# A change to a kernel

A Trainium2 kernel in Tile. Each change is traced through the code before it is run; then its result is given, and at the end why.

## The inputs

From the reference program:

~~~python
D_MODEL = 1024
BATCH = 1
SEQ = 1024
DEPTH = 2
POOL_WINDOWS = (2, 4, 8, 16)
N_POOL_GROUPS = 4
POOL_GROUP_DIM = D_MODEL // 16
POOL_WIDTH = N_POOL_GROUPS * POOL_GROUP_DIM
HEAD_DIM = 64
N_Q_HEADS = D_MODEL // 128
N_KV_HEADS = 2
GROUP = N_Q_HEADS // N_KV_HEADS
Q_WIDTH = N_Q_HEADS * HEAD_DIM
KV_WIDTH = N_KV_HEADS * HEAD_DIM
WINDOW = 128
ROT_DIM = HEAD_DIM // 4
ROPE_THETA = 500000.0
CONV_WIDTH = D_MODEL // 4
CONV_K = 3
N_BRANCHES = 3
IN_WIDTH = POOL_WIDTH + Q_WIDTH + 2 * KV_WIDTH + 3 * CONV_WIDTH + N_BRANCHES * D_MODEL
D_FF = ((8 * D_MODEL // 3 + 127) // 128) * 128
FFN_K = 3
ALPHA = (2 * DEPTH) ** 0.25
BETA = (8 * DEPTH) ** -0.25
LN_EPS = 1e-5
MASK_VALUE = -1e30
kernel_name = "hybrid_pool_swa_shortconv_deepnorm"
_drawn_inputs = setup_inputs
def setup_inputs(seed: int = 0) -> dict:
    key = jax.random.key(seed)
    ks = jax.random.split(key, 20)
    nrm = lambda k, shape, scale: jax.random.normal(k, shape, jnp.float32) * scale
    x = nrm(ks[0], (BATCH, SEQ, D_MODEL), 1.0)
    offset = jax.random.randint(ks[1], (BATCH, 1), 0, 1024, dtype=jnp.int32)
    positions = offset + jnp.arange(SEQ, dtype=jnp.int32)[None, :]
    return {
        "x": x,
        "positions": positions,
        "w_in": nrm(ks[2], (DEPTH, D_MODEL, IN_WIDTH), D_MODEL ** -0.5),
        "w_pool": nrm(ks[3], (DEPTH, N_POOL_GROUPS, POOL_GROUP_DIM, POOL_GROUP_DIM), POOL_GROUP_DIM ** -0.5),
        "pool_scale": 1.0 + nrm(ks[4], (DEPTH, POOL_WIDTH), 0.1),
        "attn_sinks": nrm(ks[5], (DEPTH, N_Q_HEADS), 0.5),
        "conv_w": nrm(ks[6], (DEPTH, CONV_K, CONV_WIDTH), CONV_K ** -0.5),
        "w_branch_a": nrm(ks[7], (DEPTH, POOL_WIDTH, D_MODEL), POOL_WIDTH ** -0.5),
        "w_branch_b": nrm(ks[8], (DEPTH, Q_WIDTH, D_MODEL), Q_WIDTH ** -0.5),
        "w_branch_c": nrm(ks[9], (DEPTH, CONV_WIDTH, D_MODEL), CONV_WIDTH ** -0.5),
        "w_o": nrm(ks[10], (DEPTH, D_MODEL, D_MODEL), BETA * D_MODEL ** -0.5),
        "ln1_g": 1.0 + nrm(ks[11], (DEPTH, D_MODEL), 0.02),
        "ln1_b": nrm(ks[12], (DEPTH, D_MODEL), 0.02),
        "w_up": nrm(ks[13], (DEPTH, D_MODEL, 2 * D_FF), D_MODEL ** -0.5),
        "ffn_conv_w": nrm(ks[14], (DEPTH, FFN_K, 2 * D_FF), FFN_K ** -0.5),
        "w_down": nrm(ks[15], (DEPTH, D_FF, D_MODEL), BETA * D_FF ** -0.5),
        "ln2_g": 1.0 + nrm(ks[16], (DEPTH, D_MODEL), 0.02),
        "ln2_b": nrm(ks[17], (DEPTH, D_MODEL), 0.02),
    }
def setup_inputs(seed=0):
    import zlib
    import numpy as np
    out = dict(_drawn_inputs(seed))
    spreads = {}
    factors = {'attn_sinks': 163.298, 'w_branch_b': 2.807}
    for name, (base, spread) in spreads.items():
        noise = np.random.default_rng([zlib.crc32(name.encode()), seed]).standard_normal(out[name].shape)
        drawn = base * np.exp(spread * noise) if base else spread * noise
        out[name] = __import__('jax').numpy.asarray(drawn.astype(out[name].dtype))
    for name, factor in factors.items():
        out[name] = (out[name] * factor).astype(out[name].dtype)
    return out
~~~

## The kernel

This version passes the check below. Parts that the changes do not touch are left out, as marked.

~~~python
import itertools
import math
from contextlib import ExitStack
import numpy as np
import concourse.bass as bass
import concourse.tile as tile
from concourse import mybir
from concourse.masks import make_identity
F32 = mybir.dt.float32
F32R = mybir.dt.float32r
I32 = mybir.dt.int32
AF = mybir.ActivationFunctionType
ALU = mybir.AluOpType
AX = mybir.AxisListType
P = 128
S = 1024
D = 1024
DEPTH = 2
HALF = 512
NKP = 4
D_FF = 2816
NFF = D_FF // P
NBLK = S // P
NJ = NFF // 2
LATE = 8
STATIONARY = ("A11", "A12", "S2", "S1", "S3", "S4", "A22")
WINDOWS = (2, 4, 8, 16)
ALPHA = (2 * DEPTH) ** 0.25
LN_EPS = 1e-5
MASK_VALUE = -1e30
SCALE = 64 ** -0.5
C_CONV, C_PSC, C_FFN = 0, 6, 8
NPAR = 8 + 3 * 2 * NFF
K_COR, K_INVW, K_LAST, K_INVF = 0, 32, 34, 36
NCST = 37
WARM = 20
MAGIC = 1.5 * 2.0 ** 23
# ... lines 38 to 46 left out
class Trunk:
    def __init__(self, ctx, tc, ins, out):
        self.tc, self.nc, self.ins, self.out = tc, tc.nc, ins, out
        pool = lambda name, bufs, **kw: ctx.enter_context(tc.tile_pool(name=name, bufs=bufs, **kw))
        self.cp = pool("consts", 1)
        self.sb = pool("sb", 1)
        self.ps = pool("ps", 1, space=bass.MemoryType.PSUM)
        self.dram = pool("dram", 1, space=bass.MemoryType.DRAM)
        self.n = 0
    BUFS = {"X": 14, "t": 6, "s": 3, "pt": 3, "q": 1, "ql": 1, "ws": 3, "w": 6}
    def name(self, tag):
        self.n += 1
        return f"{tag}_{self.n}"
    def new(self, shape, dtype, tag):
        return self.sb.tile(shape, dtype, tag=tag, name=self.name(tag), bufs=self.BUFS[tag])
    def small(self, cols, tag, bufs=4):
        return self.sb.tile([P, cols], F32, tag=tag, name=self.name(tag), bufs=bufs)
    def bank(self):
        return self.ps.tile([P, HALF], F32, tag="b", name=self.name("b"), bufs=8)
    def split(self, hi, lo, src, e_hi="scalar", e_lo="vector"):
        if e_hi == "scalar":
            self.nc.scalar.copy(hi, src)
        else:
            self.nc.vector.tensor_copy(hi, src)
        eng = self.nc.gpsimd if e_lo == "gpsimd" else self.nc.vector
        return eng.tensor_tensor(lo, src, hi.bitcast(F32), op=ALU.subtract)
    def weight(self, src, cols=1024, parts=1):
        st = self.new([P, 1024], F32, "ws")
        hi = self.new([P, 1024], F32R, "w")
        lo = self.new([P, 1024], F32R, "w")
# ... lines 77 to 80 left out
        return hi, lo
    def product(self, out, pairs, start=True, stop=True, more=False):
        n = len(pairs)
        for i, (wh, wl, xh, xl) in enumerate(pairs):
            self.nc.tensor.matmul(out, wh, xh, start=start and i == 0, stop=False, skip_group_check=more)
            self.nc.tensor.matmul(out, wh, xl, start=False, stop=False, skip_group_check=more)
            self.nc.tensor.matmul(out, wl, xh, start=False, stop=stop and i == n - 1, skip_group_check=more)
    def urgent(self):
        return self.tc.high_priority(offset=900)
    def pending(self, n=1):
        for _ in range(min(n, len(self.pend))):
            self.pend.pop(0)()
    def constants(self):
        nc, cp = self.nc, self.cp
        self.mask = self.new([P, 256], F32, "q")
        nc.gpsimd.memset(self.mask, 0.0)
        nc.gpsimd.affine_select(out=self.mask[:], in_=self.mask[:], pattern=[[1, 256]],
                                compare_op=ALU.is_gt, fill=MASK_VALUE, base=0, channel_multiplier=-1)
        nc.gpsimd.affine_select(out=self.mask[:], in_=self.mask[:], pattern=[[-1, 256]],
                                compare_op=ALU.is_ge, fill=MASK_VALUE, base=P, channel_multiplier=1)
        self.mask_r = cp.tile([P, 2, 256], F32R, name="mask_r")
        for i in range(2):
            nc.vector.tensor_copy(self.mask_r[:, i, :], self.mask[:])
        self.ident_r = cp.tile([P, P], F32R, name="ident_r")
        nc.vector.tensor_copy(self.ident_r[:], self.ident[:])
        self.cst = cp.tile([P, NCST], F32, name="cst")
        nc.scalar.dma_start(self.cst[:], self.ins["cst"])
        self.eps = cp.tile([P, 1], F32, name="eps")
        nc.vector.memset(self.eps, LN_EPS)
        self.hpi = cp.tile([P, 1], F32, name="hpi")
        nc.vector.memset(self.hpi, math.pi / 2)
    def parameters(self):
        self.par, self.sink = [], []
        for l in range(DEPTH):
            par = self.cp.tile([P, NPAR], F32, name=f"par{l}")
            self.nc.sync.dma_start(par[:], self.ins["par"][l])
            sink = self.cp.tile([P, 2, 8], F32, name=f"sink{l}")
            self.nc.sync.dma_start(sink[:, 0, :], self.ins["sinks"][l:l + 1, :].partition_broadcast(P))
            self.nc.vector.tensor_scalar(sink[:, 1, :], sink[:, 0, :], -1.0, None, op0=ALU.mult)
            self.par.append(par)
            self.sink.append(sink)
    def rope_tables(self):
        nc = self.nc
        pos = self.new([P, 64], I32, "q")
        src = self.ins["positions"].rearrange("o (c j) -> (o c) j", j=64)
        for f in range(8):
            nc.scalar.dma_start(pos[f * 16:(f + 1) * 16, :], src)
        work = self.new([P, 5, 64], F32, "ql")
        ang, turns, tab = work[:, 0, :], work[:, 1, :], work[:, 2:5, :]
        nc.vector.tensor_copy(ang, pos[:])
        nc.vector.tensor_scalar(ang, ang, self.cst[:, K_INVF:K_INVF + 1], None, op0=ALU.mult)
        nc.vector.tensor_scalar(turns, ang, 1.0 / (2 * math.pi), MAGIC, op0=ALU.mult, op1=ALU.add)
        nc.vector.tensor_scalar(turns, turns, MAGIC, None, op0=ALU.subtract)
        for c in two_pi_parts():
            nc.vector.scalar_tensor_tensor(ang, turns, -c, ang, op0=ALU.mult, op1=ALU.add)
        pi = float(np.nextafter(np.float32(math.pi), np.float32(0)))
        nc.vector.tensor_scalar(ang, ang, pi, -pi, op0=ALU.min, op1=ALU.max)
        nc.scalar.activation(tab[:, 0, :], ang, AF.Abs)
        nc.scalar.activation(tab[:, 0, :], tab[:, 0, :], AF.Sin, scale=-1.0, bias=self.hpi[:])
        nc.scalar.activation(tab[:, 1, :], ang, AF.Sin)
        nc.vector.tensor_scalar(tab[:, 2, :], tab[:, 1, :], -1.0, None, op0=ALU.mult)
        rows = self.dram.tile([3, 8, S], F32, name="rope_rows")
        for i in range(3):
            nc.scalar.dma_start(rows[i].rearrange("f (c j) -> (f c) j", j=64), tab[:, i, :])
        cos = self.new([P, S], F32, "t")
        sin = self.new([P, S], F32, "t")
        nc.vector.memset(cos, 1.0)
        nc.vector.memset(sin, 0.0)
        for base in (0, 64):
            for half in range(2):
                lo = base + 8 * half
                nc.scalar.dma_start(cos[lo:lo + 8, :], rows[0])
                nc.scalar.dma_start(sin[lo:lo + 8, :], rows[2 - half])
        self.tables = self.dram.tile([2, P, S], F32, name="rope_tables")
        nc.scalar.dma_start(self.tables[0], cos[:])
        nc.scalar.dma_start(self.tables[1], sin[:])
    def new_blocks(self, names):
        for b in names:
            self.xc[b] = [self.new([P, 4, HALF], F32R, "X") for _ in range(2)]
    def first_loads(self):
        nc = self.nc
        self.xc = {}
        self.new_blocks(("B11", "B21"))
        w0 = self.new([P, 1024], F32, "ws")
        src = self.ins["w_in"][0, 0]
        def w(c, e_lo):
            nc.sync.dma_start(w0[:, c * HALF:(c + 1) * HALF], src[:, c * HALF:(c + 1) * HALF])
            return self.made(w0[:, c * HALF:(c + 1) * HALF], e_lo)
        f = {}
# ... lines 170 to 205 left out
    def stats(self, z, halves=(0, 1), st=None):
        st = st or self.sb.tile([P, 2, 6], F32, tag="st", name=self.name("st"), bufs=4)
        for c in halves:
            self.nc.vector.bn_stats(st[:, c, :], z[:, c * HALF:(c + 1) * HALF])
        return st
    def norm(self, z, g, b, last="gpsimd", st=None, then=None):
        nc = self.nc
        st = st or self.stats(z)
        mv = self.small(2, "mv")
        nc.vector.bn_aggr(mv[:], st[:])
        sd = self.small(1, "sd")
        nc.scalar.activation(sd[:], mv[:, 1:2], AF.Sqrt, bias=self.eps[:])
        r = self.small(1, "r")
        nc.vector.reciprocal(r[:], sd[:])
        ve = self.small(1, "ve")
        nc.vector.tensor_scalar(ve[:], mv[:, 1:2], LN_EPS, None, op0=ALU.add)
        nc.vector.scalar_tensor_tensor(ve[:], ve[:], r[:], r[:], op0=ALU.mult, op1=ALU.mult)
        nc.vector.tensor_scalar(ve[:], ve[:], -0.5, 1.5, op0=ALU.mult, op1=ALU.add)
        nc.vector.tensor_tensor(r[:], r[:], ve[:], op=ALU.mult)
        if last in ("halves", "shared"):
            nc.vector.scalar_tensor_tensor(z[:], z[:], mv[:, 0:1], g[:], op0=ALU.subtract, op1=ALU.mult)
            for c in range(2):
                cs = slice(c * HALF, (c + 1) * HALF)
                if c and last == "shared":
                    nc.scalar.mul(z[:, cs], z[:, cs], r[:])
                    nc.gpsimd.tensor_tensor(z[:, cs], z[:, cs], b[:, cs], op=ALU.add)
                else:
                    nc.vector.scalar_tensor_tensor(z[:, cs], z[:, cs], r[:], b[:, cs], op0=ALU.mult, op1=ALU.add)
                if then:
                    then(cs)
            return
        nc.vector.scalar_tensor_tensor(z[:], z[:], mv[:, 0:1], g[:], op0=ALU.subtract, op1=ALU.mult)
        nc.scalar.mul(z[:], z[:], r[:])
        getattr(nc, last).tensor_tensor(z[:], z[:], b[:], op=ALU.add)
    def turn(self, name, src, i):
        ps = self.bank()
        for k in range(4):
            self.nc.tensor.transpose(ps[:, k * P:(k + 1) * P], src[:, k * P:(k + 1) * P], self.ident[:])
        hi, lo = (x[:, :, i * P:(i + 1) * P] for x in self.xc[name])
        with self.tc.high_priority(offset=300):
            self.split(hi, lo, ps[:].rearrange("p (k c) -> p k c", c=P))
    def to_first(self, y, i, spill):
        if i == 0:
            self.new_blocks(("B11", "B21"))
        self.nc.scalar.dma_start(spill, y[:])
        self.turn("B11", y[:, :HALF], i)
        self.turn("B21", y[:, HALF:], i)
    def to_second(self, x, y, i, spill):
        nc = self.nc
        if i == 0:
            self.new_blocks(("T2", "T1", "T3", "T4", "B22"))
        nc.scalar.dma_start(spill, y[:])
        v = self.new([P, 2, HALF], F32, "w")
        w = self.new([P, 2, HALF], F32, "w")
        t1, t2, t3, t4 = v[:, 0, :], v[:, 1, :], w[:, 0, :], w[:, 1, :]
        with self.tc.high_priority(offset=300):
            nc.vector.tensor_tensor(t1, y[:, :HALF], x[:, :HALF], op=ALU.subtract)
            nc.gpsimd.tensor_tensor(t3, y[:, HALF:], y[:, :HALF], op=ALU.subtract)
            nc.vector.tensor_tensor(t2, y[:, HALF:], t1, op=ALU.subtract)
            nc.vector.tensor_tensor(t4, t2, x[:, HALF:], op=ALU.subtract)
        for name, s in (("T1", t1), ("T2", t2), ("B22", y[:, HALF:]), ("T3", t3), ("T4", t4)):
            self.turn(name, s, i)
    def gains(self, l, i, tag="t"):
        g = self.new([P, D], F32, tag)
        b = self.new([P, D], F32, tag)
        self.nc.sync.dma_start(g[:], self.ins["ln"][l, i, 0:1, :].partition_broadcast(P))
        self.nc.sync.dma_start(b[:], self.ins["ln"][l, i, 1:2, :].partition_broadcast(P))
        return g, b
    def rotate(self, c, cos, sin):
        nc = self.nc
        swp = self.new([P, S], F32, "pt")
        nc.scalar.copy(swp[:], c[:])
        for base in (0, 64):
            nc.scalar.dma_start(swp[base:base + 8, :], c[base + 8:base + 16, :])
            nc.scalar.dma_start(swp[base + 8:base + 16, :], c[base:base + 8, :])
        nc.vector.tensor_tensor(c[:], c[:], cos[:], op=ALU.mult)
        nc.vector.tensor_tensor(swp[:], swp[:], sin[:], op=ALU.mult)
        nc.vector.tensor_tensor(c[:], c[:], swp[:], op=ALU.add)
        return self.parts(swp, c)
    def parts(self, hi, c):
        hi, lo = hi[:].bitcast(F32R), c[:].bitcast(F32R)
        self.split(hi, lo, c[:], "scalar", "gpsimd")
        return hi, lo
    def windows(self, u, i):
        nc, cst = self.nc, self.cst
        ping = [self.new([P, S], F32, "pt") for _ in range(2)]
        cur, steps = u, 2 + 2 * i
        for s in range(steps):
            d = 1 << s
            nxt = ping[s % 2]
            c = cst[:, K_LAST + i:K_LAST + i + 1] if s == steps - 1 else 1.0
            nc.scalar.copy(nxt[:, :d], cur[:, :d])
            nc.vector.scalar_tensor_tensor(nxt[:, d:], cur[:, :S - d], c, cur[:, d:], op0=ALU.mult, op1=ALU.add)
            cur = nxt
        nc.vector.tensor_tensor(cur[:, :16], cur[:, :16], cst[:, K_COR + 16 * i:K_COR + 16 * i + 16], op=ALU.mult)
        nc.vector.scalar_tensor_tensor(u[:], cur[:], cst[:, K_INVW + i:K_INVW + i + 1], u[:],
                                       op0=ALU.mult, op1=ALU.subtract)
    def project(self, l, tables, first):
        nc = self.nc
        st = {}
        def kv(k, v):
            st["tab"] = tables()
            hi, lo = self.rotate(k, *st["tab"])
            for n in range(2):
                own, other = slice(64 * n, 64 * n + 64), slice(64 - 64 * n, P - 64 * n)
                self.store(1, self.kd[n, own], hi[own])
                self.store(1, self.kd[n, other], lo[own])
            def keys_first():
                for c in range(2):
                    pt = self.bank()
                    for i in range(4):
                        b = 4 * c + i
                        nc.tensor.transpose(pt[:, i * P:(i + 1) * P], v[:, b * P:(b + 1) * P], self.ident[:])
                    t = self.new([P, 2, HALF], F32, "pt")
                    t = t[:].bitcast(F32R)
                    self.split(t[:, 0], t[:, 1], pt[:])
                    self.store(1, self.vd[:, :, c * HALF:(c + 1) * HALF].rearrange("a p c -> p a c"), t)
            self.todo.append((self.pairs + 1, keys_first))
        def qq(i):
            def then(*c):
                for j in range(2):
                    for n, x in enumerate(self.rotate(c[j], *st["tab"])):
                        self.store(1, self.qd[:, :, n, 2 * i + j, :].rearrange("b c q -> c b q"),
                                   x.rearrange("c (b q) -> c b q", q=P))
            return then
        def gated_conv(i):
            def then(xc, gc):
                w = lambda k: self.par[l][:, C_CONV + 3 * i + k:C_CONV + 3 * i + k + 1]
                nc.vector.tensor_tensor(xc[:], xc[:], gc[:], op=ALU.mult)
                y = st["y", i] = self.new([P, S], F32, "pt")
                nc.scalar.mul(y[:], xc[:], w(2))
                for k in (1, 0):
                    d = 2 - k
                    nc.vector.scalar_tensor_tensor(y[:, d:], xc[:, :S - d], w(k), y[:, d:], op0=ALU.mult, op1=ALU.add)
            return then
        def operand(n, hi, c):
            for i, x in enumerate(self.parts(hi, c)):
                self.store(1, self.opd[n, :, i], x)
        def gate_b(*c):
            for i in range(2):
                nc.vector.tensor_tensor(c[i][:], c[i][:], st["y", i][:], op=ALU.mult)
                operand(i, st["y", i], c[i])
        def pooled(*c):
            for i in range(2):
                self.windows(c[i], i)
                def mapped(i=i):
                    wh, wl = self.weight(self.ins["w_pool"][l, i], P)
                    hi, lo = (self.new([P, S], F32R, "pt") for _ in range(2))
                    self.split(hi[:], lo[:], c[i][:], "scalar", "gpsimd")
                    for h in range(2):
                        cs = slice(h * HALF, (h + 1) * HALF)
                        po = self.bank()
                        self.product(po[:], [(wh[:, :P], wl[:, :P], hi[:, cs], lo[:, cs])])
                        nc.scalar.mul(c[i][:, cs], po[:], self.par[l][:, C_PSC + i:C_PSC + i + 1])
                    operand(2 + i, self.new([P, S], F32, "pt"), c[i])
                self.todo.append((self.pairs + 2 + i, mapped))
        def gate(n):
            def then(*c):
                for i in range(2):
                    nc.scalar.activation(c[i][:], c[i][:], AF.Sigmoid)
                    self.store(1, self.gates[2 * n + i], c[i][:])
            return then
        gates = [gate(n) for n in range(12)]
        thens = gates[:2] + [kv, qq(0), qq(1), gates[2], gated_conv(0), gated_conv(1), gate_b, gates[3], pooled] + gates[4:]
        made, second = first or (None, None)
        if second:
            self.pend.append(lambda: None)
            self.pend.append(lambda: (second(), self.rope_tables(), self.parameters()))
        self.run_pairs([self.pair([self.ins["w_in"][l, 2 * n + i] for i in range(2)], True, then,
                                  made if n == 0 else None) for n, then in enumerate(thens)])
    def queries(self, b, n):
        q = self.new([P, 2, 4, P], F32R, "t")
        for h in range(2):
            self.nc.gpsimd.dma_start(q[64 * h:64 * h + 64], self.qd[b, 64 * n:64 * n + 64])
        return q
    def scores(self, l, b, n):
        nc = self.nc
        qs = self.qs.pop((b, n))
        nk = 256 if b else P
        k0 = (b + 1) * P - nk
        p = self.new([P, 4, 256], F32, "s")
        m = self.small(4, "m")
        pss = []
        for jj in range(2):
            ps = self.bank()
            v = ps[:].rearrange("p (a b) -> p a b", a=2)[:, :, 0:nk]
            nc.tensor.matmul(v, self.ident_r[:], self.mask_r[:, :, 256 - nk:], start=True, stop=False,
                             skip_group_check=True)
            for j in range(2):
                for part in range(2):
                    nc.tensor.matmul(v[:, j], qs[:, part, 2 * jj + j, :], self.ks[:, n, k0:k0 + nk], start=False,
                                     stop=part == 1, skip_group_check=True)
            nc.vector.tensor_reduce(m[:, 2 * jj:2 * jj + 2], v, axis=AX.X, op=ALU.max)
            pss.append(v)
        sink, turned = (self.sink[l][:, i, 4 * n:4 * n + 4] for i in range(2))
        nc.vector.scalar_tensor_tensor(m[:], m[:], -SCALE, turned, op0=ALU.mult, op1=ALU.min)
# ... lines 402 to 404 left out
        for j in range(4):
            nc.scalar.activation(p[:, j, 0:nk], pss[j // 2][:, j % 2], AF.Exp, bias=m[:, j:j + 1], scale=SCALE,
                                 accum_out=den[:, j:j + 1])
        nc.scalar.activation(es[:], es[:], AF.Exp)
# ... lines 409 to 412 left out
        return p, nk
    def flip(self, b, p, nk):
        pairs = []
        for kb in range(nk // P):
# ... lines 417 to 423 left out
        return pairs
    def attend(self, b, n, pairs):
        own, cols = slice(64 * n, 64 * n + 64), slice(b % 4 * P, b % 4 * P + P)
        po = self.bank()
        self.product(po[:], [(self.vs[:, 0, blk * P:(blk + 1) * P], self.vs[:, 1, blk * P:(blk + 1) * P],
                              t[:, 0, :], t[:, 1, :]) for blk, t in pairs])
        hi, lo = (x[own, :, cols] for x in self.ob[b // 4])
        self.split(hi, lo, po[own, :].rearrange("p (a b) -> p a b", a=4))
    def gated(self, out, sig, pairs):
        ps = self.bank()
        self.product(ps[:], pairs)
        self.nc.vector.tensor_tensor(out, sig, ps[:], op=ALU.mult)
    def merge(self, l):
# ... lines 437 to 441 left out
        def weights(name, d):
            w[name, d] = self.weight(self.ins[name][l, d])
        self.ks, self.vs = big(), big()
        nc.gpsimd.dma_start(self.ks[:], self.kd.rearrange("n p c -> p n c"))
        self.qs = {steps[0]: self.queries(*steps[0])}
        oc = [big(), big()]
        for i in range(2):
            nc.gpsimd.dma_start(oc[i][:], self.opd[i])
        weights("w_ac", 0)
        self.qs[steps[1]] = self.queries(*steps[1])
        nc.gpsimd.dma_start(self.vs[:], self.vd.rearrange("n p c -> p n c"))
        self.flush(True)
        merged = [self.new([P, 2, S], F32, "X")]
        oa = [big(), big()]
        for i in range(2):
            nc.gpsimd.dma_start(oa[i][:], self.opd[2 + i])
        self.ob = [[self.new([P, 4, HALF], F32R, "X") for _ in range(2)]]
        merged += [self.new([P, 2, S], F32, "X") for _ in range(3)]
        self.ob.append([self.new([P, 4, HALF], F32R, "X") for _ in range(2)])
        m = lambda e: merged[e // 2][:, e % 2]
        def sig(n, cs=slice(0, S)):
            t = self.new([P, S], F32, "t")
            sync.dma_start(t[:, cs], self.gates[n][:, cs])
            return t
        def unit(a, e):
# ... lines 467 to 509 left out
    def output(self, l, merged):
        nc = self.nc
        self.xc = {}
        zs = [None] * 8
        for h in range(2):
# ... lines 515 to 519 left out
            for eh in range(2):
                groups = [(0, 1), (2, 3)] if h and eh else [(0, 1, 2, 3)]
                for group in groups:
                    acc = {}
                    for kp in range(NKP):
# ... lines 525 to 531 left out
                        for t in group:
# ... lines 533 to 535 left out
                            self.product(acc[t][:], [
                                (mt[kp][:, 0, k, ts], mt[kp][:, 1, k, ts], wh[:, k * HALF:(k + 1) * HALF],
                                 wl[:, k * HALF:(k + 1) * HALF]) for k in range(2)], kp == 0, kp == NKP - 1)
                        if (kp or eh) and group[0] == 0:
                            self.pending()
                    for t in group:
                        z = zs[4 * h + t][:, eh * HALF:(eh + 1) * HALF]
                        nc.vector.scalar_tensor_tensor(z, z, ALPHA, acc[t][:], op0=ALU.mult, op1=ALU.add)
                    if eh:
                        for i in group:
                            t = 4 * h + i
                            self.norm(zs[t], g, b, "vector" if h else "gpsimd")
                            self.pend.append((lambda t=t, i=i: self.to_second(zs[i], zs[t], i, self.spill1[t])) if h else
                                             (lambda t=t, i=i: self.to_first(zs[t], i, self.spill1[t])))
    def made(self, src, e_lo="vector"):
        t = self.new([P, 2, HALF], F32R, "w")
        self.split(t[:, 0, :], t[:, 1, :], src, "scalar", e_lo)
        return t[:, 0, :], t[:, 1, :]
    def store(self, delay, dst, src):
        self.later.append((self.pairs + delay, dst, src))
    def flush(self, all=False):
        for n, dst, src in [x for x in self.later if all or x[0] <= self.pairs]:
            self.nc.sync.dma_start(dst, src if src.dtype == F32 else src.bitcast(F32))
        self.later = [] if all else [x for x in self.later if x[0] > self.pairs]
    def pair(self, srcs, parity, then, made=None):
        nc = self.nc
        st = {}
        lo, hi = slice(0, HALF), slice(HALF, 1024)
        flat = lambda x: x.rearrange("p (q c) -> p q c", c=P) if parity else x
        part = lambda x, h: (x[:].rearrange("p (q two c) -> p two q c", two=2, c=P)[:, h] if parity
                             else x[:, h * HALF:(h + 1) * HALF])
        def load(i):
            w = self.new([P, 1024], F32, "ws")
            nc.sync.dma_start(w[:], srcs[i])
            return w
        def run(ps, a, b, fresh, end):
            wh, wl = a
            xh, xl = self.xc[b]
            self.product(ps, [(wh[:, k * P:(k + 1) * P], wl[:, k * P:(k + 1) * P], xh[:, k], xl[:, k])
                              for k in range(4)], fresh, end, True)
        def begin():
# ... lines 577 to 582 left out
            st["a"] = a
            run(a[:], w11, "B11", True, False)
            u = st["u"] = self.new([P, 2, HALF], F32, "s")
            nc.scalar.copy(u[:, 0, :], a[:])
            run(b[:], w12, "B21", True, True)
            st["c"] = [self.new([P, S], F32, "t") for _ in range(2)]
            nc.vector.tensor_tensor(part(st["c"][0], 0), flat(u[:, 0, :]), flat(b[:]), op=ALU.add)
        def rest():
            a, (ca, cb), u = st["a"], st["c"], st["u"]
            a11, a12 = st["w0"][:, lo], st["w0"][:, hi]
            w1 = load(1)
            a21, a22 = w1[:, lo], w1[:, hi]
            self.flush()
            sub = lambda out, x, y: nc.gpsimd.tensor_tensor(out, x, y, op=ALU.subtract)
            s1 = self.new([P, HALF], F32, "ql")
            nc.gpsimd.tensor_tensor(s1[:], a21, a22, op=ALU.add)
            sub(a21, a11, a21)
            sub(a11, s1[:], a11)
            w2 = self.made(a11)
# ... lines 602 to 606 left out
            c, d = self.bank(), self.bank()
            run(a[:], w2, "T2", False, False)
            nc.scalar.copy(u[:, 1, :], a[:])
            run(c[:], w1, "T1", True, False)
# ... lines 611 to 622 left out
        return begin, rest
    def run_pairs(self, pairs):
        pairs[0][0]()
        self.pending()
        pairs[1][0]()
        self.pending(len(self.pend))
        pairs[0][1]()
        pairs[1][1]()
        for begin, rest in pairs[2:-2]:
            begin()
            self.due()
            rest()
        for part in (0, 1):
            for p in pairs[-2:]:
                p[part]()
                self.due()
    def due(self):
        for n, f in [x for x in self.todo if x[0] <= self.pairs]:
            f()
        self.todo = [x for x in self.todo if x[0] > self.pairs]
    def activated(self, l, f, ca, cb):
        nc, par = self.nc, self.par[l]
        t = []
        for i, c in enumerate((ca, cb)):
            j = f + i * NFF
            w = lambda k: par[:, C_FFN + 3 * j + k:C_FFN + 3 * j + k + 1]
            y = self.new([P, S], F32, "q" if i else "pt")
            nc.scalar.mul(y[:], c[:], w(2))
            for k in (1, 0):
                d = 2 - k
                nc.vector.scalar_tensor_tensor(y[:, d:], c[:, :S - d], w(k), y[:, d:], op0=ALU.mult, op1=ALU.add)
            t.append(y)
        h = t[0]
        nc.scalar.activation(h[:], h[:], AF.Silu)
        nc.vector.tensor_tensor(h[:], h[:], t[1][:], op=ALU.mult)
        if f % 2 == 0:
            self.h_even = h
            return
        view = lambda x: x[:].rearrange("p (t two c) -> p t two c", two=2, c=P)
        h0, h1 = view(self.h_even), view(h)
        a11, a21, a12, a22 = h0[:, :, 0, :], h0[:, :, 1, :], h1[:, :, 0, :], h1[:, :, 1, :]
        s = self.new([P, 2, HALF], F32, "t")
        r = self.new([P, 2, HALF], F32, "t")
        four = lambda x: x.rearrange("p (t c) -> p t c", c=P)
        s1, s3, s2, s4 = four(s[:, 0, :]), four(s[:, 1, :]), four(r[:, 0, :]), four(r[:, 1, :])
        nc.gpsimd.tensor_tensor(s1, a21, a22, op=ALU.add)
        nc.gpsimd.tensor_tensor(s3, a11, a21, op=ALU.subtract)
        nc.gpsimd.tensor_tensor(s2, s1, a11, op=ALU.subtract)
        nc.gpsimd.tensor_tensor(s4, a12, s2, op=ALU.subtract)
        blocks = zip(("A11", "A12", "A22", "S1", "S3", "S2", "S4"), (a11, a12, a22, s1, s3, s2, s4))
        for name, src in blocks:
            self.store(2, four(self.hs[STATIONARY.index(name), f // 2]), src)
    def down(self, l):
        nc = self.nc
        last = l + 1 == DEPTH
        wd = self.ins["w_down"]
        lo, hi = slice(0, HALF), slice(HALF, 1024)
        bank_a = [self.bank() for _ in range(4)]
        bank_x = [self.bank() for _ in range(4)]
        kept, t2 = [None] * NJ, [None] * NJ
        y = [None] * 8
        stages = itertools.cycle(("ws", "X", "s"))
        def operands(n, name, j, late):
            st = self.new([P, 1024], F32, next(stages))
            if late or (n == 0 and j < 4):
                both = self.new([P, 2, 1024], F32R, "X")
                wh, wl = both[:, 0, :], both[:, 1, :]
            else:
                wh, wl = self.new([P, 1024], F32R, "w")[:], self.new([P, 1024], F32R, "w")[:]
            nc.sync.dma_start(st[:, lo], self.hs[n, j])
            w0, w1 = wd[l, 2 * j], wd[l, 2 * j + 1]
            other = None
            if name == "A11":
                nc.sync.dma_start(st[:, hi], w0[:, lo])
            elif name == "A12":
                nc.sync.dma_start(st[:, hi], w1[:, lo])
            elif name == "S2":
                b1 = self.new([P, 1024], F32, next(stages))
                nc.sync.dma_start(b1[:], w0)
                nc.sync.dma_start(st[:, hi], w1[:, hi])
                if j % 2 == 0:
                    kept[j] = self.new([P, 2, 2, HALF], F32, "X")
                if j % 4 == 0:
                    t2[j] = self.new([P, 4, HALF], F32, "X")
                k, other = kept[j - j % 2][:, j % 2], t2[j - j % 4][:, j % 4]
                nc.gpsimd.tensor_tensor(k[:, 0, :], b1[:, hi], b1[:, lo], op=ALU.subtract)
                nc.gpsimd.tensor_tensor(other, st[:, hi], k[:, 0, :], op=ALU.subtract)
                nc.gpsimd.tensor_tensor(k[:, 1, :], st[:, hi], b1[:, hi], op=ALU.subtract)
            elif name in ("S1", "S3"):
                other = kept[j - j % 2][:, j % 2, int(name == "S3"), :]
            elif name == "S4":
                nc.sync.dma_start(st[:, hi], w1[:, hi])
            else:
                nc.sync.dma_start(st[:, hi], w1[:, lo])
                nc.gpsimd.tensor_tensor(st[:, hi], t2[j - j % 4][:, j % 4], st[:, hi], op=ALU.subtract)
            if other is None:
                self.split(wh, wl, st[:], "scalar", "gpsimd" if n > 4 and j % 2 else "vector")
            else:
                self.split(wh[:, lo], wl[:, lo], st[:, lo])
                self.split(wh[:, hi], wl[:, hi], other)
            return wh, wl
        def add(q, odd, cs, ps, first, op):
            z = y[2 * q + odd][:, cs]
            with self.urgent():
                if first:
                    nc.vector.scalar_tensor_tensor(z, z, ALPHA, ps, op0=ALU.mult, op1=op)
                else:
                    nc.vector.tensor_tensor(z, z, ps, op=op)
        def step(banks, q, ops, first, end):
            wh, wl = ops
            ts = slice(q * P, (q + 1) * P)
            self.product(banks[q][:], [(wh[:, ts], wl[:, ts], wh[:, hi], wl[:, hi])], first, end, True)
        plan = [
            ("A11", bank_a, True, False, [(0, lo, True, ALU.add)]),
            ("A12", bank_x, True, True, [(0, lo, False, ALU.add)]),
            ("S2", bank_a, False, False, [(0, hi, True, ALU.add)]),
            ("S1", bank_x, True, False, [(1, hi, True, ALU.add)]),
            ("S3", bank_a, False, True, [(1, hi, False, ALU.add), (1, lo, True, ALU.add)]),
            ("S4", bank_x, False, True, [(0, hi, False, ALU.add)]),
            ("A22", bank_a, True, True, [(1, lo, False, ALU.subtract)]),
        ]
        for n, (name, banks, fresh, closes, reads) in enumerate(plan):
            if n == 5:
                g, b = self.gains(l, 1)
            held = []
            for j in range(NJ):
                if n == 0 and j == 3:
                    self.flush(True)
                late = last and n == 6 and j >= NJ - LATE
                ops = operands(n, name, j, late)
                if late:
                    held.append((j, ops))
                    continue
                for q in range(4):
                    step(banks, q, ops, fresh and j == 0, closes and j == NJ - 1)
                if n == 0 and j == 6:
                    for t in range(8):
                        y[t] = self.new([P, D], F32, "pt" if t in (0, 1, 2) else "q" if t == 3 else "t")
                        nc.sync.dma_start(y[t][:], self.spill1[t])
                if n == 6 and j in (3, 5, 7, 9):
                    self.pending()
            for q in range(4):
                for j, ops in held:
                    step(banks, q, ops, False, j == NJ - 1)
                for odd, cs, first, op in reads:
                    add(q, odd, cs, banks[q][:], first, op)
                if n >= 5:
                    self.finish(l, 2 * q + n - 5, y, g, b)
    def finish(self, l, t, y, g, b):
        nc = self.nc
        z = y[t]
        if l + 1 < DEPTH:
            self.norm(z, g, b, "vector" if t == 7 else "gpsimd")
            self.pend.append(lambda: self.to_second(y[t - 1], z, t // 2, self.spill[t]) if t % 2
                             else self.to_first(z, t // 2, self.spill[t]))
        elif t == 7:
            out = lambda cs: (nc.sync if cs.start else nc.scalar).dma_start(self.out[t, :, cs], z[:, cs])
            self.norm(z, g, b, "halves", None, out)
        else:
            self.norm(z, g, b, "vector")
            nc.sync.dma_start(self.out[t], z[:])
    def feed_forward(self, l):
        self.hs = self.dram.tile([7, NJ, P, HALF], F32, name=f"h_blocks{l}")
        self.run_pairs([self.pair([self.ins["w_up"][l, 2 * f + i] for i in range(2)], False,
                                  lambda ca, cb, f=f: self.activated(l, f, ca, cb)) for f in range(NFF)])
        self.down(l)
    def load_tables(self):
        cos, sin = self.new([P, S], F32, "t"), self.new([P, S], F32, "t")
        self.nc.sync.dma_start(cos[:], self.tables[0])
        self.nc.sync.dma_start(sin[:], self.tables[1])
        return cos, sin
    def run(self):
        self.pend, self.later, self.todo, self.pairs = [], [], [], 0
        self.spill = self.dram.tile([8, P, D], F32, name="spill")
        self.spill1 = self.dram.tile([8, P, D], F32, name="spill1")
        self.kd = self.dram.tile([2, P, S], F32, name="k_parts")
        self.vd = self.dram.tile([2, P, S], F32, name="v_parts")
        self.qd = self.dram.tile([NBLK, P, 2, 4, P], F32, name="q_parts")
        self.opd = self.dram.tile([4, P, 2, S], F32, name="branch_parts")
        self.gates = self.dram.tile([24, P, S], F32, name="gates")
        with self.tc.manual_schedule(engines={mybir.EngineType.SP, mybir.EngineType.PE}):
            warm = self.small(1, "warm", 1)
            self.nc.vector.memset(warm, 0.0)
            self.nc.scalar.copy(warm[:], warm[:])
            self.ident = self.cp.tile([P, P], F32, name="ident")
            make_identity(self.nc, self.ident)
            hot = self.bank()
            for i in range(WARM):
                self.nc.tensor.transpose(hot[:, 0:P], self.ident[:], self.ident[:])
            first = self.first_loads()
            self.constants()
            for l in range(DEPTH):
                self.project(l, self.load_tables, first if l == 0 else None)
                self.merge(l)
                self.feed_forward(l)
def column_tiles(w, order=None):
    k, n = w.shape
    t = w.reshape(k // P, P, n // P, P).transpose(2, 1, 0, 3)
    if order is not None:
        t = t[order]
    return np.ascontiguousarray(t).reshape(-1, P, k)
def per_partition(v):
    t = v.reshape(-1, v.shape[-1] // P, P)
    return t.transpose(2, 1, 0).reshape(P, -1)
# ... lines 827 to 839 left out
        u, q, k, v, xc, gb, gc, gates = np.split(w, np.cumsum([256, 512, 128, 128, 256, 256, 256]), axis=1)
# ... lines 841 to 848 left out
        wac.append(np.concatenate([a, c], axis=2).reshape(4, 2, P, 512).transpose(0, 2, 1, 3).reshape(4, P, 1024))
# ... lines 850 to 875 left out
def kernel(**inputs):
# ... lines 877 to 880 left out
    aps = {n: nc.dram_tensor(f"in_{n}", a.shape, mybir.dt.from_np(a.dtype), kind="ExternalInput").ap()
           for n, a in arrays.items()}
    out = nc.dram_tensor("out_0", (8, P, D), F32, kind="ExternalOutput").ap()
# ... lines 884 to 889 left out
~~~

## The check

Each version is built for the chip and then run in the instruction-level simulator with its race detector on. The run must end, and the outputs must be finite and agree with the reference within bounds. A version can fail by a data race, a semaphore race, a deadlock, NaN or inf, wrong values, a read of memory that it has not written, or a refusal by the build. The simulator fills memory that was never written with NaN and refuses most reads of bytes that still belong to an earlier tile. Tile gives a tile its slot at its first write; tiles of one tag take their slots in the order in which the code first writes them, while other ready work may be reordered; a deadlock over slots is found when the kernel is built.

## Change 1, to the kernel above

~~~diff
--- before.py
+++ after.py
@@ -92,22 +92,21 @@
             self.pend.pop(0)()
     def constants(self):
         nc, cp = self.nc, self.cp
-        self.mask = self.new([P, 256], F32, "q")
+        self.mask = self.new([P, 256], F32, "ql")
         nc.gpsimd.memset(self.mask, 0.0)
         nc.gpsimd.affine_select(out=self.mask[:], in_=self.mask[:], pattern=[[1, 256]],
                                 compare_op=ALU.is_gt, fill=MASK_VALUE, base=0, channel_multiplier=-1)
         nc.gpsimd.affine_select(out=self.mask[:], in_=self.mask[:], pattern=[[-1, 256]],
                                 compare_op=ALU.is_ge, fill=MASK_VALUE, base=P, channel_multiplier=1)
-        self.mask_r = cp.tile([P, 2, 256], F32R, name="mask_r")
-        for i in range(2):
-            nc.vector.tensor_copy(self.mask_r[:, i, :], self.mask[:])
+        self.mask_r = cp.tile([P, 1, 256], F32R, name="mask_r")
+        nc.vector.tensor_copy(self.mask_r[:, 0, :], self.mask[:])
         self.ident_r = cp.tile([P, P], F32R, name="ident_r")
         nc.vector.tensor_copy(self.ident_r[:], self.ident[:])
         self.cst = cp.tile([P, NCST], F32, name="cst")
         nc.scalar.dma_start(self.cst[:], self.ins["cst"])
-        self.eps = cp.tile([P, 1], F32, name="eps")
+        both = cp.tile([P, 2], F32, name="biases")
+        self.eps, self.hpi = both[:, 0:1], both[:, 1:2]
         nc.vector.memset(self.eps, LN_EPS)
-        self.hpi = cp.tile([P, 1], F32, name="hpi")
         nc.vector.memset(self.hpi, math.pi / 2)
     def parameters(self):
         self.par, self.sink = [], []
@@ -121,13 +120,13 @@
             self.sink.append(sink)
     def rope_tables(self):
         nc = self.nc
-        pos = self.new([P, 64], I32, "q")
         src = self.ins["positions"].rearrange("o (c j) -> (o c) j", j=64)
+        work = self.cp.tile([P, 5, 64], F32, name="angles")
+        pos = work[:, 4, :].bitcast(I32)
         for f in range(8):
-            nc.scalar.dma_start(pos[f * 16:(f + 1) * 16, :], src)
-        work = self.new([P, 5, 64], F32, "ql")
+            nc.gpsimd.dma_start(pos[f * 16:(f + 1) * 16, :], src)
         ang, turns, tab = work[:, 0, :], work[:, 1, :], work[:, 2:5, :]
-        nc.vector.tensor_copy(ang, pos[:])
+        nc.vector.tensor_copy(ang, pos)
         nc.vector.tensor_scalar(ang, ang, self.cst[:, K_INVF:K_INVF + 1], None, op0=ALU.mult)
         nc.vector.tensor_scalar(turns, ang, 1.0 / (2 * math.pi), MAGIC, op0=ALU.mult, op1=ALU.add)
         nc.vector.tensor_scalar(turns, turns, MAGIC, None, op0=ALU.subtract)
@@ -136,12 +135,15 @@
         pi = float(np.nextafter(np.float32(math.pi), np.float32(0)))
         nc.vector.tensor_scalar(ang, ang, pi, -pi, op0=ALU.min, op1=ALU.max)
         nc.scalar.activation(tab[:, 0, :], ang, AF.Abs)
-        nc.scalar.activation(tab[:, 0, :], tab[:, 0, :], AF.Sin, scale=-1.0, bias=self.hpi[:])
+        nc.scalar.activation(tab[:, 0, :], tab[:, 0, :], AF.Sin, scale=-1.0, bias=self.hpi)
         nc.scalar.activation(tab[:, 1, :], ang, AF.Sin)
         nc.vector.tensor_scalar(tab[:, 2, :], tab[:, 1, :], -1.0, None, op0=ALU.mult)
         rows = self.dram.tile([3, 8, S], F32, name="rope_rows")
         for i in range(3):
-            nc.scalar.dma_start(rows[i].rearrange("f (c j) -> (f c) j", j=64), tab[:, i, :])
+            nc.gpsimd.dma_start(rows[i].rearrange("f (c j) -> (f c) j", j=64), tab[:, i, :])
+        self.rows = rows
+    def rope_spread(self):
+        nc, rows = self.nc, self.rows
         cos = self.new([P, S], F32, "t")
         sin = self.new([P, S], F32, "t")
         nc.vector.memset(cos, 1.0)
@@ -149,11 +151,11 @@
         for base in (0, 64):
             for half in range(2):
                 lo = base + 8 * half
-                nc.scalar.dma_start(cos[lo:lo + 8, :], rows[0])
-                nc.scalar.dma_start(sin[lo:lo + 8, :], rows[2 - half])
+                nc.sync.dma_start(cos[lo:lo + 8, :], rows[0])
+                nc.sync.dma_start(sin[lo:lo + 8, :], rows[2 - half])
         self.tables = self.dram.tile([2, P, S], F32, name="rope_tables")
-        nc.scalar.dma_start(self.tables[0], cos[:])
-        nc.scalar.dma_start(self.tables[1], sin[:])
+        nc.sync.dma_start(self.tables[0], cos[:])
+        nc.sync.dma_start(self.tables[1], sin[:])
     def new_blocks(self, names):
         for b in names:
             self.xc[b] = [self.new([P, 4, HALF], F32R, "X") for _ in range(2)]
@@ -214,7 +216,7 @@
         mv = self.small(2, "mv")
         nc.vector.bn_aggr(mv[:], st[:])
         sd = self.small(1, "sd")
-        nc.scalar.activation(sd[:], mv[:, 1:2], AF.Sqrt, bias=self.eps[:])
+        nc.scalar.activation(sd[:], mv[:, 1:2], AF.Sqrt, bias=self.eps)
         r = self.small(1, "r")
         nc.vector.reciprocal(r[:], sd[:])
         ve = self.small(1, "ve")
@@ -284,7 +286,7 @@
         return self.parts(swp, c)
     def parts(self, hi, c):
         hi, lo = hi[:].bitcast(F32R), c[:].bitcast(F32R)
-        self.split(hi, lo, c[:], "scalar", "gpsimd")
+        self.split(hi, lo, c[:], "vector", "gpsimd")
         return hi, lo
     def windows(self, u, i):
         nc, cst = self.nc, self.cst
@@ -308,8 +310,8 @@
             hi, lo = self.rotate(k, *st["tab"])
             for n in range(2):
                 own, other = slice(64 * n, 64 * n + 64), slice(64 - 64 * n, P - 64 * n)
-                self.store(1, self.kd[n, own], hi[own])
-                self.store(1, self.kd[n, other], lo[own])
+                self.store(self.kd[n, own], hi[own])
+                self.store(self.kd[n, other], lo[own])
             def keys_first():
                 for c in range(2):
                     pt = self.bank()
@@ -319,13 +321,13 @@
                     t = self.new([P, 2, HALF], F32, "pt")
                     t = t[:].bitcast(F32R)
                     self.split(t[:, 0], t[:, 1], pt[:])
-                    self.store(1, self.vd[:, :, c * HALF:(c + 1) * HALF].rearrange("a p c -> p a c"), t)
+                    self.store(self.vd[:, :, c * HALF:(c + 1) * HALF].rearrange("a p c -> p a c"), t)
             self.todo.append((self.pairs + 1, keys_first))
         def qq(i):
             def then(*c):
                 for j in range(2):
                     for n, x in enumerate(self.rotate(c[j], *st["tab"])):
-                        self.store(1, self.qd[:, :, n, 2 * i + j, :].rearrange("b c q -> c b q"),
+                        self.store(self.qd[:, :, n, 2 * i + j, :].rearrange("b c q -> c b q"),
                                    x.rearrange("c (b q) -> c b q", q=P))
             return then
         def gated_conv(i):
@@ -340,7 +342,7 @@
             return then
         def operand(n, hi, c):
             for i, x in enumerate(self.parts(hi, c)):
-                self.store(1, self.opd[n, :, i], x)
+                self.store(self.opd[n, :, i], x)
         def gate_b(*c):
             for i in range(2):
                 nc.vector.tensor_tensor(c[i][:], c[i][:], st["y", i][:], op=ALU.mult)
@@ -363,14 +365,15 @@
             def then(*c):
                 for i in range(2):
                     nc.scalar.activation(c[i][:], c[i][:], AF.Sigmoid)
-                    self.store(1, self.gates[2 * n + i], c[i][:])
+                    nc.scalar.dma_start(self.gates[2 * n + i], c[i][:])
             return then
         gates = [gate(n) for n in range(12)]
         thens = gates[:2] + [kv, qq(0), qq(1), gates[2], gated_conv(0), gated_conv(1), gate_b, gates[3], pooled] + gates[4:]
         made, second = first or (None, None)
         if second:
             self.pend.append(lambda: None)
-            self.pend.append(lambda: (second(), self.rope_tables(), self.parameters()))
+            self.pend.append(lambda: (second(), self.parameters()))
+            self.todo.append((1, self.rope_spread))
         self.run_pairs([self.pair([self.ins["w_in"][l, 2 * n + i] for i in range(2)], True, then,
                                   made if n == 0 else None) for n, then in enumerate(thens)])
     def queries(self, b, n):
@@ -389,7 +392,7 @@
         for jj in range(2):
             ps = self.bank()
             v = ps[:].rearrange("p (a b) -> p a b", a=2)[:, :, 0:nk]
-            nc.tensor.matmul(v, self.ident_r[:], self.mask_r[:, :, 256 - nk:], start=True, stop=False,
+            nc.tensor.matmul(v, self.ident_r[:], self.mask_r[:, :, 256 - nk:].to_broadcast([P, 2, nk]), start=True, stop=False,
                              skip_group_check=True)
             for j in range(2):
                 for part in range(2):
@@ -450,7 +453,6 @@
         weights("w_ac", 0)
         self.qs[steps[1]] = self.queries(*steps[1])
         nc.gpsimd.dma_start(self.vs[:], self.vd.rearrange("n p c -> p n c"))
-        self.flush(True)
         merged = [self.new([P, 2, S], F32, "X")]
         oa = [big(), big()]
         for i in range(2):
@@ -544,19 +546,16 @@
                     if eh:
                         for i in group:
                             t = 4 * h + i
-                            self.norm(zs[t], g, b, "vector" if h else "gpsimd")
+                            with self.urgent():
+                                self.norm(zs[t], g, b, "vector" if h else "gpsimd")
                             self.pend.append((lambda t=t, i=i: self.to_second(zs[i], zs[t], i, self.spill1[t])) if h else
                                              (lambda t=t, i=i: self.to_first(zs[t], i, self.spill1[t])))
     def made(self, src, e_lo="vector"):
         t = self.new([P, 2, HALF], F32R, "w")
         self.split(t[:, 0, :], t[:, 1, :], src, "scalar", e_lo)
         return t[:, 0, :], t[:, 1, :]
-    def store(self, delay, dst, src):
-        self.later.append((self.pairs + delay, dst, src))
-    def flush(self, all=False):
-        for n, dst, src in [x for x in self.later if all or x[0] <= self.pairs]:
-            self.nc.sync.dma_start(dst, src if src.dtype == F32 else src.bitcast(F32))
-        self.later = [] if all else [x for x in self.later if x[0] > self.pairs]
+    def store(self, dst, src):
+        self.nc.gpsimd.dma_start(dst, src if src.dtype == F32 else src.bitcast(F32))
     def pair(self, srcs, parity, then, made=None):
         nc = self.nc
         st = {}
@@ -592,7 +591,6 @@
             a11, a12 = st["w0"][:, lo], st["w0"][:, hi]
             w1 = load(1)
             a21, a22 = w1[:, lo], w1[:, hi]
-            self.flush()
             sub = lambda out, x, y: nc.gpsimd.tensor_tensor(out, x, y, op=ALU.subtract)
             s1 = self.new([P, HALF], F32, "ql")
             nc.gpsimd.tensor_tensor(s1[:], a21, a22, op=ALU.add)
@@ -671,7 +669,7 @@
         nc.gpsimd.tensor_tensor(s4, a12, s2, op=ALU.subtract)
         blocks = zip(("A11", "A12", "A22", "S1", "S3", "S2", "S4"), (a11, a12, a22, s1, s3, s2, s4))
         for name, src in blocks:
-            self.store(2, four(self.hs[STATIONARY.index(name), f // 2]), src)
+            self.store(four(self.hs[STATIONARY.index(name), f // 2]), src)
     def down(self, l):
         nc = self.nc
         last = l + 1 == DEPTH
@@ -746,9 +744,7 @@
                 g, b = self.gains(l, 1)
             held = []
             for j in range(NJ):
-                if n == 0 and j == 3:
-                    self.flush(True)
-                late = last and n == 6 and j >= NJ - LATE
+                late = n == 6 and j >= NJ - (LATE if last else 6)
                 ops = operands(n, name, j, late)
                 if late:
                     held.append((j, ops))
@@ -772,7 +768,8 @@
         nc = self.nc
         z = y[t]
         if l + 1 < DEPTH:
-            self.norm(z, g, b, "vector" if t == 7 else "gpsimd")
+            with self.urgent():
+                self.norm(z, g, b, "vector" if t == 7 else "gpsimd")
             self.pend.append(lambda: self.to_second(y[t - 1], z, t // 2, self.spill[t]) if t % 2
                              else self.to_first(z, t // 2, self.spill[t]))
         elif t == 7:
@@ -787,12 +784,12 @@
                                   lambda ca, cb, f=f: self.activated(l, f, ca, cb)) for f in range(NFF)])
         self.down(l)
     def load_tables(self):
-        cos, sin = self.new([P, S], F32, "t"), self.new([P, S], F32, "t")
+        cos, sin = self.new([P, S], F32, "q"), self.new([P, S], F32, "pt")
         self.nc.sync.dma_start(cos[:], self.tables[0])
         self.nc.sync.dma_start(sin[:], self.tables[1])
         return cos, sin
     def run(self):
-        self.pend, self.later, self.todo, self.pairs = [], [], [], 0
+        self.pend, self.todo, self.pairs = [], [], 0
         self.spill = self.dram.tile([8, P, D], F32, name="spill")
         self.spill1 = self.dram.tile([8, P, D], F32, name="spill1")
         self.kd = self.dram.tile([2, P, S], F32, name="k_parts")
@@ -811,6 +808,7 @@
                 self.nc.tensor.transpose(hot[:, 0:P], self.ident[:], self.ident[:])
             first = self.first_loads()
             self.constants()
+            self.rope_tables()
             for l in range(DEPTH):
                 self.project(l, self.load_tables, first if l == 0 else None)
                 self.merge(l)
~~~

### Trace

1. Hunks, in order.
- constants: mask moves from tag "q" to "ql"; `mask_r` shrinks to [P,1,256]; `eps` and `hpi` become columns of one tile.
- rope_tables: `pos` becomes a bitcast of `work[:, 4, :]` in the constants pool; its DMAs move to gpsimd; the second half becomes `rope_spread`, on sync.
- norm, Sin: bias operands lose `[:]`.
- parts: the hi half is made on vector.
- store/flush: the delay list is gone; stores go out at once on gpsimd; gates go out on scalar.
- project: `rope_spread` goes into `todo` with key 1.
- scores: the mask operand is broadcast.
- output, finish: norm runs under `urgent`.
- down: `late` now also holds for layer 0, `j >= NJ - 6`.
- load_tables: cos takes "q" (1 slot), sin takes "pt" (3 slots).
- run: `rope_tables` is called after `constants`.

2. Mask and biases. The mask takes 1024 B of "ql", whose other tile is `s1` at 2048 B. Its last reader is the single copy into `mask_r`, which is emitted before any `s1`. Both bias columns are written by memsets before the Sqrt or Sin activations read them. Operands stay [P,1] fp32. This place closes.

3. Rope angles. Does `pos`, sharing bytes with `tab[:, 2, :]`, get overwritten early? `work[:, 2:5, :]` makes `tab[:, 2]` equal to `work[:, 4]`, the same bytes. They are written by eight DMAs, read by `tensor_copy(ang, pos)`, and written again by the last `tensor_scalar(tab[:, 2, :], ...)`, which itself depends on `ang` through the Sin. Eight DMAs of 16 partitions cover all 128. `cst` is loaded in `constants`, called earlier. No read precedes its write.

4. rope_spread. Is `self.tables` defined before `load_tables`? `run_pairs` issues begin and rest of pairs 0 and 1, then `begin(); self.due(); rest()` for pair 2, which is `kv`. The increment of `self.pairs` is in left-out lines of pair; the passing code's `(self.pairs + 1, keys_first)` implies one count per pair, so key 1 is met after two pairs. `kv` then calls `tables()` when its own `then` runs, which needs that pair's products. The SP order puts the table writes before the reads, and the DRAM tile carries the wait.
Tag "t" has 6 slots: pairs 0 and 1 take four, `kv`'s c[0] one, cos and sin two more. The seventh waits for a gate tile of pair 0, freed by a scalar DMA that needs nothing later. No cycle.

5. Tables in "q" and "pt". sin holds one of three "pt" slots until qq(1). Meanwhile come swp for k, two `t` of `keys_first`, and four swp for q, each freed by its own store. Two free slots suffice, with slots taken from a free pool. In layer 1, "q" was y[3] and "pt" y[0..2]; their last readers are in `pend`, emptied by `self.pending(len(self.pend))` before `kv`. This closes.

6. Stores on gpsimd. Both sides are F32 after `src.bitcast(F32)`, so nothing is cast. Removing `flush` removes only the delay; later loads of kd, vd, qd, opd and hs read the same DRAM tiles, whose writes are tracked. The q store is 128×8 runs of 512 B, 1024 in all, 64 per engine over 16 engines. Nothing found.

7. parts. The hi copy now takes the `else` branch of `split`, `vector.tensor_copy`, with an F32R output, as `mask_r` and `ident_r` already have. `lo` subtracts whatever `hi` came to hold. The Trainium skill does not say how this dtype rounds on VectorE, so the residue carries a small doubt.

8. scores. `mask_r[:, :, 256 - nk:]` is [P,1,nk], broadcast to [P,2,nk], matching `v`. A step of 0 in a later dim leaves the partitions on dim 0. The row of 256 values serves both halves, which were equal copies.

9. down, layer 0, n = 6. `late = n == 6 and j >= NJ - (LATE if last else 6)`: with NJ = 11 and l = 0 this is j ≥ 5. First, space in "X" (14 slots): at j = 3, t2 holds 3 tiles, one popped `to_first` takes 4 for B11 and B21, and a stage may take 1. By j = 10 the held operands are 6, t2 is 1, B is 4, stage 1: 12. It fits.

10. What else does the late branch skip? The loop body is
`if late: held.append((j, ops)); continue`
and, after it,
`if n == 6 and j in (3, 5, 7, 9): self.pending()`.
At entry to n = 6, `pend` holds four entries from n = 5: `finish(l, 2 * q + n - 5, ...)` with t = 0, 2, 4, 6, all `to_first` with i = 0, 1, 2, 3. Before the change, j = 3, 5, 7, 9 popped all four. Now j = 5, 7, 9 reach `continue`, so only j = 3 pops, i = 0. Entries i = 1, 2, 3 stay. The held loop calls `step`, `add` and `finish`, none of which pops. n = 6 then appends four `to_second`, so `pend` has seven entries.

11. Does anything pop them before B11 is read? `down` ends, `feed_forward` ends, and `project(1, ...)` runs. `second` is None there, so no entry is put in. `run_pairs` begins with `pairs[0][0]()` and only afterwards `self.pending()`. `begin` contains `run(a[:], w11, "B11", True, False)`, with moving operands `xh[:, k], xl[:, k]`, each all 512 columns of a [P,4,512] tile. `turn` writes only `[:, :, i * P:(i + 1) * P]`; with i = 0 alone done, columns 128..511 of the hi and lo tiles of B11 are unwritten. `run(b[:], w12, "B21", ...)` has the same gap. Lines 577 to 582 of `begin` are left out; they set up `a`, `b`, `w11` and `w12`, and the printed calls to `pending` are elsewhere.

12. Could Tile order the later writes ahead of the matmul? Dependencies follow the traced order: the matmul is traced first, so the later `split` into these columns is a write after a read. PE is also under `manual_schedule`, so the transposes of i = 1..3 come after the matmuls. The early read is certain on every schedule. The "X" slots held weights and operands earlier (`kept`, stages, `both`), so the bytes are an earlier tile's.

13. Does the build meet a cycle first? After `begin` of pair 0, the remaining `to_first` calls write tiles that already have slots, after finished matmuls. In "t", y[4..7] take four, and g and b free two after the last norms, enough for c[0] of pairs 0 and 1 before `pending(len)` releases y. Banks: `bank_x` is free since n = 5 and `bank_a` after the adds. No cycle.

14. urgent around norm only alters priority; the data dependencies stay.

15. Weighing. Steps 2 to 9 give no certain fault; step 7 leaves a doubt about accuracy only. Steps 10 to 12 give a certain one at the start of layer 1: three `to_first` calls are skipped, and the first projection reads 384 of 512 columns of B11 that this tile never received. The forecast is a refused read of memory not written, or still another tile's.

Verdict before the run: it reads memory that it has not written, or goes out of bounds (chance of passing: 4 in 100).

### Result

The version read memory that it had not written, or went out of bounds.

~~~text
RuntimeError: Attempt to read data for sbuf tensor X_1633_10224 (id: 1299) accessed memory that's potentially conflicting with
  - X_1470_9222 (line 61, 
~~~

## Trying a fix

Steps 10 to 12 found it: X_1633_10224 is likely a B11 part, and X_1470_9222 an earlier tile on its bytes; the message is cut after "line 61". The pops at j = 5, 7 and 9 must run for held operands too, ahead of layer 1's first product.

~~~diff
--- before.py
+++ after.py
@@ -749,7 +749,7 @@
                 if late:
                     held.append((j, ops))
-                    continue
-                for q in range(4):
-                    step(banks, q, ops, fresh and j == 0, closes and j == NJ - 1)
+                else:
+                    for q in range(4):
+                        step(banks, q, ops, fresh and j == 0, closes and j == NJ - 1)
                 if n == 0 and j == 6:
                     for t in range(8):
~~~

All four `to_first` entries now run inside n = 6, so both B11 and B21 are whole before `begin` reads them, and `pend` enters layer 1 with four entries. No tile in "X" is added: six held, four blocks, one t2 and up to two stages make 13 of 14. The turns use banks freed after n = 5. In the last layer `pend` is empty. A fault later in layer 1, hidden until now, or the accuracy of `parts` remains the risk, and a small one. Chance of passing: 85 in 100.

The patched version passed the check.

The passing run confirms that running the pops on late trips too is enough, and that no later fault hides behind the first; it was not run on a chip. The patch cures the fault, keeps all of change 1 and adds no wait beyond the pops. One wording is too strong: the pops at "j = 5, 7 and 9 must run". Any later place before layer 1's `pairs[0][0]()` with free banks for the turns would serve; these three entries take no new tile in "X", since the entry with i = 0 made all four.

## Why change 1 failed

The deciding rule, refusal of bytes that still belong to an earlier tile, is the checker's; the missing pops come from the code. The passing kernel was protected because `late` needed `last`, so all four pops ran in layer 0. On a chip (not run) the matmuls would be issued before the missing columns were written and would multiply stale data, so the harm is real.

The trace in hindsight. The forecast was right, by the right cause. Steps 10 to 12 decided it, and their counts agree with the code: seven entries left in `pend`, and 384 of 512 columns unfilled. Step 4 rests on the left-out increment of `self.pairs`, and step 11 on the left-out start of `begin`. The first result settles that the build finds no cycle first (step 13). The patched version passes with the rest of the change kept, which settles the doubt in step 7 within the check's bounds.

To carry over. When a change widens a condition whose branch ends in `continue`, list the side calls later in the loop body that those trips now skip, and count whether deferred work still empties before its results are read.
